# A change to a kernel

A Trainium2 kernel in raw Bass. Each change is traced through the code before it is run; then its result is given, and at the end why.

## The inputs

From the reference program:

~~~python
D_MODEL = 1024
BATCH = 1
SEQ = 512
DEPTH = 1
CHUNK = 64
QBLK = 128
MEM_LEN = 256
EPS = 1e-6
POOL_WIDTH = D_MODEL // 4
POOL_GROUPS = 4
POOL_GDIM = POOL_WIDTH // POOL_GROUPS
POOL_WINDOWS = (2, 4, 8, 16)
RWKV_WIDTH = D_MODEL // 4
RWKV_HEAD = 64
RWKV_HEADS = RWKV_WIDTH // RWKV_HEAD
D_DECAY_LORA = 64
D_AAA_LORA = 64
D_GATE_LORA = 128
RWKV_COLS = 3 * RWKV_WIDTH + D_DECAY_LORA + D_AAA_LORA + D_GATE_LORA
RWKV_SPLITS = tuple(int(i) for i in np.cumsum(
    [RWKV_WIDTH, RWKV_WIDTH, RWKV_WIDTH, D_DECAY_LORA, D_AAA_LORA]))
RWKV_GN_EPS = 64e-5
DIFF_WIDTH = D_MODEL // 2
DIFF_HEADS = 4
DIFF_VDIM = DIFF_WIDTH // DIFF_HEADS
DIFF_QK = DIFF_VDIM // 2
DIFF_COLS = 3 * DIFF_WIDTH
P_IN = POOL_WIDTH + RWKV_COLS + DIFF_COLS
XA_HEADS = 4
XA_HEAD = D_MODEL // XA_HEADS
D_FF = 2816
CONV_W = 3
F32 = jnp.float32
SGU_CHUNK = 128
SGU_GROUPS = 4
SGU_GROUP_DIM = 128
SGU_WIDTH = SGU_GROUPS * SGU_GROUP_DIM
N_HEADS = 8
HEAD_DIM = 64
IDX_HEADS = 8
IDX_DIM = 64
def setup_inputs(seed=0):
    out = dict(first_inputs(seed))
    for name, value in second_inputs(seed + 1).items():
        if name != "x":
            out[name + "_2"] = value
    for name, value in third_inputs(seed + 2).items():
        if name != "x":
            out[name + "_3"] = value
    return out
def setup_inputs(seed=0):
    import zlib
    import numpy as np
    out = dict(_drawn_inputs(seed))
    spreads = {}
    factors = {'xa_norm_g': 4.752, 'mem_norm_g': 3.297, 'xa_q_norm': 3.771, 'xa_k_norm': 4.059}
    for name, (base, spread) in spreads.items():
        noise = np.random.default_rng([zlib.crc32(name.encode()), seed]).standard_normal(out[name].shape)
        drawn = base * np.exp(spread * noise) if base else spread * noise
        out[name] = __import__('jax').numpy.asarray(drawn.astype(out[name].dtype))
    for name, factor in factors.items():
        out[name] = (out[name] * factor).astype(out[name].dtype)
    return out
~~~

## The kernel

This version passes the check below. Parts that the changes do not touch are left out, as marked.

~~~python
from contextlib import ExitStack, contextmanager
import math
import numpy as np
import concourse.bass as bass
from concourse import mybir
F32 = mybir.dt.float32
F32R = mybir.dt.float32r
ALU = mybir.AluOpType
ACT = mybir.ActivationFunctionType
AX = mybir.AxisListType.X
P = 128
D = 1024
# ... lines 13 to 20 left out
CH = 64
NCH = S // CH
HD = 64
C3 = 88
NC3 = T3 // C3
SLOTS = 4
# ... lines 27 to 56 left out
def shape_constants():
# ... lines 58 to 61 left out
    half = HD // 2
    rot = np.zeros((P, P))
    for p in range(P):
        if p % HD < half:
            rot[p + half, p] = -1.0
        else:
            rot[p - half, p] = 1.0
    upper = (i[:, None] <= i[None, :]) * 1.0
    sq = np.concatenate([ident, ones, blk, rot, upper], axis=1)
# ... lines 71 to 83 left out
    win = np.array([2, 4, 8, 16])[(np.arange(256) // 64)]
    recip_count = (1.0 / np.minimum(t[None, :] + 1, win[:, None])).reshape(2, P, S).transpose(1, 0, 2)
    chunk_keep = np.broadcast_to((t % CH != 0) * 1.0, (P, S))
    gdn_keep = np.broadcast_to((np.arange(T3) % C3 != 0) * 1.0, (P, T3))
    j = np.arange(S) - 3 * P
    dist = np.abs(i[:, None] - j[None, :]).astype(np.float64)
    dist[(j[None, :] // 64) > (i[:, None] // 64)] = 1.0e32
    pos = np.arange(S, dtype=np.float32)
# ... lines 92 to 97 stand in the diff
    parts = {"c_square": sq, "c_levels_r": lr, "c_levels_g": lg, "c_recip_count": recip_count,
             "c_chunk_keep": chunk_keep, "c_gdn_keep": gdn_keep, "c_dist": dist, "c_cos": cos, "c_sin": sin,
             "c_causal": causal, "c_causal88": causal88}
    return {k: np.ascontiguousarray(v, dtype=np.float32) for k, v in parts.items()}
class Slabs:
    def __init__(self, nc, ctx, stream, total):
        self.nc = nc
# ... lines 105 to 152 left out
    def refill(self, sp, first, count):
        count = min(count, self.total - SLOTS - first)
        turns = count // SLOTS
        if turns > 1:
            with sp.Fori(0, turns) as turn:
                for j in range(SLOTS):
                    n = first + j
                    sp.wait_ge(self.lo_ready, turn * SLOTS + (n + 1))
                    sp.dma_start(self.ring[:, n % SLOTS:n % SLOTS + 1, :],
                                 self.stream[bass.ds(turn * SLOTS + (n + SLOTS), 1)].rearrange("o p n -> p o n")
                                 ).then_inc(self.loaded[n % SLOTS], 16)
        else:
            turns = 0
        for n in range(first + turns * SLOTS, first + count):
            sp.wait_ge(self.lo_ready, n + 1)
            sp.dma_start(self.ring[:, n % SLOTS, :], self.stream[n + SLOTS]).then_inc(self.loaded[n % SLOTS], 16)
class Feed:
    def __init__(self, K, ctx, steps, rows, shape, norm=None, parts=ROW_PARTS, at=None, split=0):
        self.parts, self.split = parts, split
        self.norm, self.tiles = norm, shape[0] if len(shape) > 1 else 1
        self.nc, self.slabs, self.rows, self.steps, self.n0 = K.nc, K.slabs, rows, steps, K.slabs.n
# ... lines 174 to 180 left out
    def refill(self, sp):
        self.slabs.refill(sp, self.n0 + 1, self.steps)
# ... lines 183 to 232 left out
    nc.tensor.matmul(to, lhsT[0], rhs[0], start=start, stop=False)
    nc.tensor.matmul(to, lhsT[0], rhs[1], start=False, stop=False)
    return nc.tensor.matmul(to, lhsT[1], rhs[0], start=False, stop=stop)
def exact_hi(nc, to, lhsT, rhs, start):
    nc.tensor.matmul(to, lhsT[0], rhs[0], start=start, stop=False)
    nc.tensor.matmul(to, lhsT[1], rhs[0], start=False, stop=False)
def warm(K, bank, count, cols=512):
# ... lines 240 to 243 left out
        self.eng, self.sem, self.n = eng, sem, 0
# ... lines 245 to 248 left out
class Core:
    def __init__(self, nc, ctx, stream, total):
        self.nc, self.ctx = nc, ctx
        self.ps = ctx.enter_context(nc.psum_tensor("ps", [P, 8, 512], F32))
        self.slabs = Slabs(nc, ctx, stream, total)
# ... lines 254 to 259 left out
        self.ident, self.ones, self.blk, self.rot, self.upper = (self.sq[:, n * P:(n + 1) * P] for n in range(5))
# ... lines 261 to 266 left out
    def sem(self, name):
        self.count += 1
        self.in_use.append(self.nc.alloc_semaphore(name=f"{name}_{self.count}"))
        return self.in_use[-1]
# ... lines 271 to 311 left out
    arrived, set_up = K.sem("inputs_arrived"), K.sem("eps_set")
# ... lines 313 to 334 left out
    def __init__(self, K, ctx, src, dst, gain, cols, arrived=None):
        self.arrived = arrived
        self.K, self.src, self.dst, self.gain, (self.lo, self.hi) = K, src, dst, gain, cols
# ... lines 338 to 341 left out
        self.squared, self.added, self.summed, self.rooted, self.inverted, self.spread, self.normed = (
            K.sem(n) for n in ("squared", "added", "summed", "rooted", "inverted", "spread", "normed"))
# ... lines 344 to 346 left out
        K, nc = self.K, self.K.nc
# ... lines 348 to 355 left out
        K, nc = self.K, self.K.nc
# ... lines 357 to 366 left out
        K, nc = self.K, self.K.nc
# ... lines 368 to 383 left out
def norm_stage(K, src, dst, gain, cols, transfers=None):
# ... lines 385 to 402 left out
def residual_norm(K, ctx, gain, cols, arrived=None):
# ... lines 404 to 407 left out
        self.before = filled_before
# ... lines 409 to 415 left out
    def products(self, pe, product, drained=None):
# ... lines 417 to 449 left out
    def product(i, b, start, stop, part=None):
        to, lhsT, rhs = K.ps[:, b, 0:cols], cut(feed.slab(i), b * P, (b + 1) * P), feed.acts(i)
# ... lines 452 to 458 left out
    def __init__(self, K, ctx, gain, n, scale=None, known=False, arrived=None, src=None, like=None, apart=False, at=OPERAND_AT):
        self.K, self.n, self.arrived, self.bias = K, n, arrived, K.eps_col
        self.src = src or (lambda k: K.h[:, k, 0:n])
# ... lines 462 to 478 left out
        K = self.K
        self.gain, self.split, self.known, self.before = gain, split, known, None
        self.hi_ready, self.lo_ready = K.sem("normed_hi_ready"), K.sem("normed_lo_ready")
        self.squared, self.added, self.summed, self.rooted, self.inverted, self.spread, self.scaled = (
            K.sem(f"norm_{name}") for name in ("squared", "added", "summed", "rooted", "inverted", "spread", "scaled"))
    def come_from(self, before):
        self.split, self.before = True, before
# ... lines 486 to 495 left out
        self.K.nc.vector.scalar_tensor_tensor(out=self.lo[:, k], in0=self.shaped(self.src(k)), scalar=self.K.vec(self.gain, k),
                                              in1=self.hi[:, k].bitcast(F32), op0=ALU.mult, op1=ALU.subtract).then_inc(self.lo_ready, 1)
# ... lines 498 to 509 left out
        K = self.K
# ... lines 511 to 515 left out
        K = self.K
# ... lines 517 to 524 left out
        K = self.K
# ... lines 526 to 531 left out
        K = self.K
# ... lines 533 to 544 left out
        self.K.nc.vector.scalar_tensor_tensor(out=self.lo[:, k, META:T3], in0=self.h[:, k, 0:S], scalar=self.gains.both[:, k:k + 1],
                                              in1=self.hi[:, k, META:T3].bitcast(F32), op0=ALU.mult, op1=ALU.subtract).then_inc(self.lo_ready, 1)
# ... lines 547 to 572 left out
        self.K, self.ins, self.meta = K, ins, K.xn[:, :, 0:META]
# ... lines 574 to 577 left out
        K, nc = self.K, self.K.nc
# ... lines 579 to 588 left out
        self.K, self.h, self.to, self.rows, self.factor = K, K.h, K.xn, rows, factor
# ... lines 590 to 592 left out
        self.squared, self.added, self.summed, self.rooted, self.inverted, self.spread, self.kept, self.gained, self.normed = (
            K.sem(f"last_{n}") for n in ("squared", "added", "summed", "rooted", "inverted", "spread", "kept", "gained", "normed"))
# ... lines 595 to 639 left out
    def __init__(self, K, rows, name, tiles, banks, behind=0, early=False, first=0):
        self.K, self.nc, self.slabs, self.rows, self.tiles, self.count = K, K.nc, K.slabs, rows, tiles, tiles + behind
        self.n = rows.n
        self.n0 = K.slabs.n
# ... lines 644 to 646 left out
        self.turns = banks // len(self.halves)
        self.norm_at = 2 if rows.arrived else 1 if early or rows.before or self.turns < 6 else 3
        self.drained = K.sem(f"{name}_drained")
# ... lines 650 to 657 left out
    def sync(self, sp):
        self.slabs.refill(sp, self.n0 + 1, self.count)
# ... lines 660 to 662 left out
        slabs, rows, n = self.slabs, self.rows, self.n0 + i
# ... lines 664 to 701 left out
        rows, slabs = self.rows, self.slabs
# ... lines 703 to 723 left out
        rows, slabs = self.rows, self.slabs
# ... lines 725 to 743 left out
class Ffn(Columns):
    def __init__(self, K, ctx, name, rows, ups, downs, parts=None):
# ... lines 746 to 757 left out
    def tensor(self, pe):
        slabs, rows, nc = self.slabs, self.rows, self.nc
        for i in range(self.ups):
            if i >= self.turns:
                pe.wait_ge(self.drained, i - self.turns + 1)
# ... lines 763 to 804 left out
    def add_residual(self, dve, cols, then=None):
# ... lines 806 to 831 left out
        self.K, self.then = K, then
# ... lines 833 to 838 left out
    def sync(self, sp):
        self.feed.refill(sp)
# ... lines 841 to 855 left out
        K, feed, then = self.K, self.feed, self.then
# ... lines 857 to 866 left out
        self.K, self.minus_lambda, self.ins = K, minus_lambda, ins
# ... lines 868 to 871 left out
        self.arrived, self.summed, self.exped = (K.sem(n) for n in ("lambda_arrived", "lambda_summed", "lambda_exped"))
# ... lines 873 to 887 left out
class Pool:
    STEPS = 10
    def __init__(self, K, w, pool_u, y, ins):
        self.K, self.u, self.y, self.ins, self.w = K, pool_u, y, ins, w
# ... lines 892 to 895 left out
        self.arrived, self.chain = K.sem("pool_arrived"), K.sem("pool_chain")
    def start_product(self):
        self.filled = self.K.sem("pool_filled")
    def sync(self, sp):
        sp.dma_start(self.recip, self.ins["c_recip_count"]).then_inc(self.arrived, 16)
        sp.dma_start(self.w[:], self.ins["pool_w"]).then_inc(self.arrived, 16)
    def step(self, pool, at):
# ... lines 903 to 905 left out
        elif at < 9:
            n, shift = (at - 1) // 2, 1 << (at - 1) // 2
            s = sums[:, n % 2]
            pool.wait_ge(self.chain, at)
# ... lines 910 to 916 left out
        else:
            pool.wait_ge(self.chain, at)
            ins_ = nc.gpsimd.tensor_tensor(diff, diff, self.u[:, :, 16:16 + S], ALU.subtract)
        ins_.then_inc(self.chain, 1)
        pool.wait_ge(self.chain, at + 1)
    def tensor(self, pe):
        K = self.K
# ... lines 924 to 926 left out
        K = self.K
# ... lines 928 to 931 left out
def front_1_stage(K, y, pool_u, z, V, diff_qk, diff_v, dist, minus_lambda, pooled, ins):
    nc = K.nc
    POOL, QK, DV, TILES = 8, 10, 18, 22
    TANH, KK, RK, NORM = 5, 8, 12, 13
# ... lines 936 to 946 left out
    with ExitStack() as local:
        rows = Rows(K, local, "mix_norm_g", S, arrived=K.x_arrived)
        cols = Columns(K, rows, "mix1", TILES, 6)
# ... lines 950 to 956 left out
        drained = cols.drained
# ... lines 958 to 962 left out
        with K.stage() as block:
# ... lines 964 to 981 left out
            def _(pe):
                for i in range(TILES):
                    if cols.turns <= i < DV:
                        pe.wait_ge(drained, i - cols.turns + 1)
# ... lines 986 to 1079 left out
            def _(dve):
                link = Chain(dve, chain)
                def mix(n):
# ... lines 1083 to 1179 left out
    ready, drained = K.sem("turned"), K.sem("turned_out")
# ... lines 1181 to 1198 left out
class LowerBlocks:
    def __init__(self, K, groups, sets, lower, inverse, part, wide, sides, amat, invT, unit):
        self.K, self.nc, self.groups, self.sets = K, K.nc, groups, sets
        self.lower, self.inverse, self.part, self.wide, self.sides = lower, inverse, part, wide, sides
# ... lines 1203 to 1207 left out
    def turned(self, g, n):
# ... lines 1209 to 1245 left out
def rwkv_chunk_stage(K, V, tok, out, ins):
# ... lines 1247 to 1251 left out
    PAIRS, LOTS = 2, 4
    with ExitStack() as local:
# ... lines 1254 to 1257 left out
        lower, inverse, part, wide = (K.buf(local, f"rwkv_lower_{n}", [P, 1, *shape]) for n, shape in (
            ("blocks", (BASE, BASE)), ("inverses", (BASE, BASE)), ("part", (BASE * BASE // 4,)), ("turned", (BASE, SQUARE))))
# ... lines 1260 to 1264 left out
        arrived, zeroed, b_zeroed, a_zeroed, unit_set, chain, a_ready, b_ready, r_ready, placed, ak_masked, rb_masked, w_filled, w_out, zh_filled, turned_h, zh_out, invh_out, dh_filled, low_out, low_ready, x_filled = (K.sem(f"rwkv_{n}") for n in (
            "masks_arrived", "blocks_zeroed", "b_zeroed", "A_zeroed", "unit_set", "chunk_chain", "a_blocks_ready", "b_blocks_ready", "r_blocks_ready",
            "inverses_placed", "ak_masked", "rb_masked", "w_filled", "w_out", "zh_filled", "turned_h", "zh_out", "invh_out", "dh_filled", "low_out", "low_ready", "x_filled"))
        filled, drained, raw_out = ([K.sem(f"rwkv_{n}_{q}") for q in range(PAIRS)] for n in ("pairs_filled", "A_drained", "raw_out"))
        z_filled, z_out, turned, inv_out, d_filled, d_added = ([K.sem(f"rwkv_{n}_{lot}") for lot in range(LOTS)] for n in (
            "z_filled", "z_out", "turned", "inv_out", "d_filled", "d_added"))
        half = [slice(o * CH, (o + 1) * CH) for o in range(2)]
# ... lines 1272 to 1295 left out
        with K.stage() as block:
# ... lines 1297 to 1400 left out
            def _(dve):
# ... lines 1402 to 1406 left out
                for q in range(PAIRS):
                    dve.wait_ge(filled[q], AMAT + 1)
                    for o in range(2):
                        nc.vector.tensor_tensor(blocks(amat, q, o), pair(q, 0)[:, :, half[o]], mask(0), ALU.mult).then_inc(drained[q], 1)
# ... lines 1411 to 1430 left out
            def _(act):
# ... lines 1432 to 1436 left out
                def copy(n, b, to):
                    for q in range(PAIRS):
                        act.wait_ge(filled[q], n + 1)
                        for o in range(2):
                            nc.scalar.activation(to(q, o), pair(q, b)[:, :, half[o]], ACT.Copy).then_inc(raw_out[q], 1)
# ... lines 1442 to 1450 left out
                for lot in range(LOTS):
                    act.wait_ge(z_filled[lot], 1)
                    nc.scalar.activation(of(prod, lot), z_bank(lot), ACT.Copy).then_inc(z_out[lot], 1)
                    act.wait_ge(turned[lot], 1)
# ... lines 1455 to 1470 left out
class Memory:
    SLABS = 16
    def __init__(self, K, ctx, mem, k, v, ins):
        self.K, self.mem, self.k, self.v, self.ins = K, mem, k, v, ins
        self.rows = Rows(K, ctx, "mem_norm_g", MEM, src=mem, arrived=[a for a in (K.sem("mem_arrived_first"), K.sem("mem_arrived_rest")) for _ in range(KT // 2)])
        self.n0 = K.slabs.n
        K.slabs.n += self.SLABS
        self.k_out, self.v_out, self.half_filled = K.sem("xa_k_out"), K.sem("xa_v_out"), K.sem("xa_v_filled")
    def sync(self, sp):
        for j in range(2):
            sp.dma_start(self.mem(4 * j, 4), self.ins["mem"][:, 4 * j:4 * j + 4, :]).then_inc(self.rows.arrived[4 * j], 16)
        self.K.slabs.refill(sp, self.n0 + 1, self.SLABS)
    def bank(self, j):
        return 7 - j % 2
    def product(self, pe, j):
        K, nc, rows, n = self.K, self.K.nc, self.rows, self.n0 + j
# ... lines 1487 to 1497 left out
        else:
            half, step = divmod(j - KT, 4)
            if step == 0:
                pe.wait_ge(self.v_out if half else self.k_out, 2 if half else KT)
# ... lines 1502 to 1515 left out
    def take_values(self, act, half):
        K = self.K
        for t in range(2):
            if t:
                act.wait_ge(K.slabs.used, self.n0 + KT + 4 * half + 4)
            else:
                act.wait_ge(self.half_filled, half + 1)
            K.nc.scalar.activation(self.v[:, t, half * 512:(half + 1) * 512], K.ps[:, 6 + t, :], ACT.Copy, scale=self.rows.rstd[:, t:t + 1]).then_inc(self.v_out, 1)
def rwkv_scan_stage(K, V, tok, mats, y, memory):
# ... lines 1525 to 1529 left out
    with ExitStack() as local:
# ... lines 1531 to 1535 left out
        u_filled, u_ready, s_filled, s_ready, y_filled, y_out, chain, cleared = (K.sem(n) for n in (
# ... lines 1537 to 1539 left out
        half = [slice(o * HD, (o + 1) * HD) for o in range(2)]
# ... lines 1541 to 1546 left out
        with K.stage() as block:
# ... lines 1548 to 1621 left out
            def _(dve):
# ... lines 1623 to 1625 left out
                for c in range(NCH):
# ... lines 1627 to 1640 left out
                    for q in range(PAIRS):
                        for o in range(2):
                            nc.vector.scalar_tensor_tensor(out=state[half[o], (c + 1) % 2, q, half[o]], in0=pairs(P, 2 + c % 2, P)[half[o], q, half[o]],
                                                           scalar=p_end[half[o], q, c:c + 1], in1=kept[half[o], q, :], op0=ALU.mult, op1=ALU.add).then_inc(s_ready, 1)
# ... lines 1645 to 1690 left out
def head_norm_stage(K, groups, beside, jobs, tile_rows, tile_count):
# ... lines 1692 to 1702 left out
    with ExitStack() as local:
# ... lines 1704 to 1716 left out
        turned, even_out, odd_out = K.sem("tok_turned"), K.sem("tok_even_out"), K.sem("tok_odd_out")
# ... lines 1718 to 1723 left out
        def take(e, n):
            src, place, t0, k = lots[n]
            e.wait_ge(turned, n + 1)
# ... lines 1727 to 1734 left out
        with K.stage() as block:
            @block.tensor
            def _(pe):
                def turn(n):
# ... lines 1739 to 1743 left out
                    last.then_inc(turned, 1)
# ... lines 1745 to 1839 left out
def attention_stage(K, units, rows, scores, value, place, bias=None, diagonal=None, parts=1, ramp=False, minus_lambda=None, width=HD, value_rows=None, first=None, late=None, woven=None, paired=False, depth=2):
# ... lines 1841 to 1855 left out
    with ExitStack() as local:
# ... lines 1857 to 1862 left out
        padded, spread, scored, maxed, exped, inverted, p_ready, turned, pT_out, o_filled, o_out, chain = (K.sem(n) for n in (
# ... lines 1864 to 1874 left out
        with K.stage() as block:
# ... lines 1876 to 1879 left out
            def _(pe):
# ... lines 1881 to 1891 left out
                def transposes(u):
# ... lines 1893 to 1903 left out
                    last.then_inc(turned, 1)
# ... lines 1905 to 1980 left out
            def _(act):
                def exps(u):
                    keys = units[u][2] * rows
                    if u >= KEEP:
                        act.wait_ge(turned, u - KEEP + 1)
# ... lines 1986 to 1990 left out
                def turned_out(u):
                    kt = units[u][2]
                    act.wait_ge(turned, u + 1)
# ... lines 1994 to 2084 left out
class LateNorm:
    COLS = P
    def __init__(self, K, root, tiles, from_unit):
        self.K, self.root, self.from_unit = K, root, from_unit
        self.pieces = []
        for n, kind, x, width in tiles:
            self.pieces += [(n, lo, None, kind, x, width) for lo in range(0, width, self.COLS)]
            self.pieces += [(n, 0, j, kind, x, width) for j in range(2)]
        self.applied = K.sem("late_applied")
    def vector(self, dve, link, u):
# ... lines 2095 to 2097 left out
        n, lo, j, kind, x, width = self.pieces[u]
# ... lines 2099 to 2101 left out
        else:
            nc.vector.scalar_tensor_tensor(out=x[:, j, :], in0=x[:, j, :], scalar=self.K.vec(f"xa_{kind}_norm", j), in1=self.root[:, n, 0:width],
# ... lines 2104 to 2107 left out
def cross_front_stage(K, rows, q, k, y, root):
# ... lines 2109 to 2113 left out
    place = {lane: n for n, lane in enumerate(line)}
    with ExitStack() as local:
# ... lines 2116 to 2125 left out
        with K.stage() as block:
# ... lines 2127 to 2131 left out
            def _(pe):
# ... lines 2133 to 2143 left out
                for i in range(TILES):
                    if i >= cols.turns:
                        pe.wait_ge(drained, i - cols.turns + 1)
# ... lines 2147 to 2181 left out
            def _(dve):
                def norm(lane):
                    n, (kind, h) = place[lane], lane
# ... lines 2185 to 2189 left out
                    for j in range(2):
                        ins_ = nc.vector.scalar_tensor_tensor(out=x[:, j, :], in0=x[:, j, :], scalar=K.vec(f"xa_{kind}_norm", j), in1=at, op0=ALU.mult, op1=ALU.mult)
# ... lines 2192 to 2219 left out
def conv_ffn_1(K, rows, y, then):
    nc = K.nc
    with ExitStack() as local:
# ... lines 2223 to 2229 left out
        conv, gelu, chain, multiplied = (K.sem(n) for n in ("conv_done", "gelu_done", "conv_chain", "ffn_multiplied"))
        with K.stage() as block:
# ... lines 2232 to 2254 left out
            def _(dve):
                link = Chain(dve, chain)
# ... lines 2257 to 2294 left out
def block_2_slabs(a):
# ... lines 2296 to 2301 left out
    parts.append(columns_slabs(a["w_ff_in_2"], range(0, FF2, P)))
# ... lines 2303 to 2342 left out
        nc.gpsimd.tensor_tensor(vg[:, c, :], vg[:, c, :], self.ln[:, 1, :], ALU.add).then_inc(self.normed, 1)
def front_2_stage(K, sgu, rows, u, vg, q, v, k, k_odd, qi, ki, wi, scores, spare, ins):
    nc = K.nc
    IDX, QI, VG, KK, QQ, UU, VV, SLABS = 0, 1, 5, 9, 13, 17, 21, 25
    LOGITS, heads = 11, 8
    roped_tiles = [(ki[0:HD, 0, :], HD)] + [(x[:, t, :], P) for x in (qi, k, q) for t in range(4)]
    KEYS = 5
    ROT = [6, 7, 8, 9, 10, 11, 12, 13, 14, 15, 16, 17, 18]
# ... lines 2351 to 2358 stand in the diff
    line = [lane for group in lanes for lane in group]
    place = {lane: n for n, lane in enumerate(line)}
    table, part, relu = spare[:, 0:2, :], spare[:, 2:4, :], spare[:, 4:6, :]
    wide_w = spare[:, 6, :]
    with ExitStack() as local:
# ... lines 2364 to 2372 stand in the diff
        def lane_bank(lane):
            return K.ps[:, 6 + place[lane] % 2, :]
        def free(e, lane):
            if place[lane] < 2:
# ... lines 2377 to 2387 stand in the diff
                sp.dma_start(table[:, 0, :], ins["c_cos"]).then_inc(arrived, 16)
# ... lines 2389 to 2407 stand in the diff
                        last.then_inc(weights_turned, 1)
                    elif kind == "logit":
                        i, h = 1 + n // heads, n % heads
                        pe.wait_ge(roped, 5)
                        pe.wait_ge(key_twice, 1)
                        nc.tensor.matmul(to[:, 0:keys(n)], qi[:, h // 2, i * P:(i + 1) * P], ki[:, h % 2, 0:keys(n)], start=True, stop=True).then_inc(logit_filled, 1)
                    else:
# ... lines 2415 to 2418 left out
                for i in range(SLABS):
                    def beside(kt, i=i):
                        at = {1: 0, 3: 1, 5: 2, 7: 3}.get(kt, 9)
                        if at < len(lanes[i]):
                            lane_work(lanes[i][at])
# ... lines 2424 to 2432 left out
                    if VG <= j < KK:
                        pe.wait_ge(taken, j - VG + 1)
                    elif j >= 0:
# ... lines 2436 to 2438 left out
            def _(act):
                def take(to, j, filled, first, func):
# ... lines 2441 to 2444 left out
                    nc.scalar.activation(to[:, j - first, :], K.ps[:, bank(j), :], func, scale=rows.rstd[:, j - first:j - first + 1]).then_inc(taken, 1)
                cols.start_hi(act)
                for i in range(SLABS):
                    for kind, n in lanes[i]:
                        if kind == "weights":
                            act.wait_ge(weights_turned, 1)
                            nc.scalar.activation(wi[:].rearrange("p i h -> p (i h)"), lane_bank((kind, n))[:, 0:32], ACT.Copy,
                                                 scale=float(64.0 ** -0.5 * 8.0 ** -0.5)).then_inc(weights_out, 1)
                        if kind == "logit":
                            act.wait_ge(logit_filled, n + 1)
                            if n >= 2:
                                act.wait_ge(summed, n - 1)
                            nc.scalar.activation(relu[:, n % 2, 0:keys(n)], lane_bank((kind, n))[:, 0:keys(n)], ACT.Relu).then_inc(relued, 1)
                    cols.ahead_hi(act, i)
                    if i == 7:
                        act.wait_ge(roped, 1)
                        act.wait_ge(keys_cleared, 2)
                        nc.scalar.activation(ki[HD:P, 1, :], ki[0:HD, 0, :], ACT.Copy).then_inc(key_twice, 1)
# ... lines 2463 to 2465 left out
                    if 0 <= i - ROT[KEYS] - 1 < 4:
                        t = i - ROT[KEYS] - 1
                        act.wait_ge(roped, KEYS + t + 1)
                        nc.scalar.activation(k_odd[HD:P, t, :], k[HD:P, t, :], ACT.Copy).then_inc(keys_parted, 1)
                    if i == 13:
                        sgu.root(act)
                    if UU < i <= UU + 4:
                        t = i - UU - 1
                        act.wait_ge(drained, UU - 4 + t + 1)
                        nc.scalar.activation(u[:, t, :], u[:, t, :], ACT.Gelu_apprx_tanh).then_inc(gelu_done, 1)
                for j in range(VV, SLABS):
                    take(v, j, v_filled, VV, ACT.Copy)
            @block.vector
            def _(dve):
                link = Chain(dve, chain)
                def rope(n):
                    x, size = roped_tiles[n]
                    dve.wait_ge(cos_done, n + 1)
                    dve.wait_ge(rot_out, n + 1)
                    nc.vector.tensor_tensor(x, x, part[0:size, n % 2, :], ALU.add).then_inc(roped, 1)
# ... lines 2486 to 2500 stand in the diff
                            dve.wait_ge(weights_out, 1)
                            if h == 0:
                                ins_ = nc.vector.tensor_scalar(sc, relu[:, n % 2, 0:keys(n)], wi[:, row, 0:1], None, ALU.mult)
                            else:
                                dve.wait_ge(summed, n)
                                ins_ = nc.vector.scalar_tensor_tensor(out=sc, in0=relu[:, n % 2, 0:keys(n)], scalar=wi[:, row, h:h + 1], in1=sc, op0=ALU.mult, op1=ALU.add)
                            ins_.then_inc(summed, 1)
# ... lines 2508 to 2510 left out
                        elif kind == "mix":
                            dve.wait_ge(mix_filled, n + 1)
                            dve.wait_ge(roped, len(roped_tiles))
                            if n >= 2:
                                dve.wait_ge(multiplied, n - 1)
                            nc.vector.tensor_tensor(part[:, n % 2, :], src, sgu.b[:, n, :], ALU.add).then_inc(mix_out, 1)
                    if not (VG <= i < KK or i >= VV):
                        cols.done(dve, i)
                        src = K.ps[:, bank(i), :]
                        if i == IDX:
                            nc.vector.tensor_tensor(wide_w[HD:HD + 8], src[HD:HD + 8], rows.scale[HD:HD + 8], ALU.mult).then_inc(weights_in, 1)
                            nc.vector.tensor_tensor(ki[0:HD, 0, :], src[0:HD], rows.scale[0:HD], ALU.mult).then_inc(drained, 1)
                        elif QQ <= i < UU:
                            nc.vector.scalar_tensor_tensor(out=q[:, i - QQ, :], in0=src, scalar=HD ** -0.5, in1=rows.scale, op0=ALU.mult, op1=ALU.mult).then_inc(drained, 1)
                        else:
# ... lines 2526 to 2534 stand in the diff
                    if i == 13:
                        sgu.invert(dve, link)
                    if 14 <= i < 18:
                        sgu.centre(dve, i - 14)
            @block.gpsimd
            def _(pool):
                nc.gpsimd.memset(ki[HD:P, 0, :], 0.0).then_inc(keys_cleared, 1)
                pool.wait_ge(keys_cleared, 1)
                nc.gpsimd.memset(ki[0:HD, 1, :], 0.0).then_inc(keys_cleared, 1)
                pool.wait_ge(keys_cleared, 2)
                rows.add(pool)
                pool.wait_ge(rows.added, KT - 1)
                nc.gpsimd.memset(k_odd[0:HD], 0.0).then_inc(keys_cleared, 1)
# ... lines 2548 to 2554 stand in the diff
                    if n >= len(roped_tiles) - 4:
                        sgu.gain(pool, n - len(roped_tiles) + 4)
                pool.wait_ge(sgu.normed, 4)
                pool.wait_ge(keys_parted, 4)
                nc.gpsimd.memset(k[HD:P], 0.0).then_inc(keys_cleared, 1)
                pool.wait_ge(keys_cleared, 4)
                for g in range(4):
                    pool.wait_ge(mix_out, g + 1)
                    pool.wait_ge(gelu_done, g + 1)
                    nc.gpsimd.tensor_tensor(u[:, g, :], u[:, g, :], part[:, g % 2, :], ALU.mult).then_inc(multiplied, 1)
LATE_GATES = 2
def gates_select_stage(K, rows, gate, scores, mask, spare, ins):
# ... lines 2567 to 2569 left out
    with ExitStack() as local:
# ... lines 2571 to 2576 left out
        arrived, chain = K.sem("causal_arrived"), K.sem("select_chain")
        with K.stage() as block:
# ... lines 2579 to 2583 left out
            def _(pe):
                for i in range(TILES):
                    if i >= cols.turns:
                        pe.wait_ge(drained, i - cols.turns + 1)
# ... lines 2588 to 2602 left out
            def _(dve):
                link = Chain(dve, chain)
# ... lines 2605 to 2631 left out
class WovenMerge:
    BANKS, FIRST, SLABS, KS = (1, 3), 4, 4, 4
    def __init__(self, K, room, x, gate, merged):
        self.K, self.x, self.gate, self.merged = K, x, gate, merged
        self.n0 = K.slabs.n
        K.slabs.n += self.SLABS
# ... lines 2638 to 2641 left out
    def sync(self, sp):
        self.K.slabs.refill(sp, self.n0 + 1, self.SLABS)
# ... lines 2644 to 2661 left out
    def scalar(self, act, n):
        if n < self.KS:
            self.K.nc.scalar.activation(self.hi[:, n], self.x[:, n, :], ACT.Copy).then_inc(self.hi_ready, 1)
        for i in range(2, self.SLABS + 2):
# ... lines 2666 to 2676 left out
    def vector(self, dve, n):
# ... lines 2678 to 2683 left out
        for i in range(2, self.SLABS + 2):
# ... lines 2685 to 2691 left out
def merge_stage(K, yb, gate, merged):
    nc = K.nc
    filled, gated, late = K.sem("merge_filled"), K.sem("merge_gated"), K.sem("merge_late_gates")
    with ExitStack() as local:
# ... lines 2696 to 2701 left out
        with K.stage() as block:
            @block.sync
            def _(sp):
                feed.refill(sp)
# ... lines 2706 to 2739 left out
    def sync(self, sp):
        self.out.sync(sp)
        self.ffn.sync(sp)
# ... lines 2743 to 2780 left out
def block_2_mixer(K, rows, y, ins):
    with ExitStack() as mix:
        yb, u = y[:, 0:4, :], y[:, 4:8, :]
        q, v, k, k_odd, qi = (K.buf(mix, n, [P, 4, S]) for n in ("dsa_q", "dsa_v", "dsa_k", "dsa_k_odd", "index_q"))
        wi = K.buf(mix, "index_weights", [P, 4, 8])
        more = K.buf(mix, "branch_gates", [P, 4, S])
# ... lines 2787 to 2876 left out
def mix_in_3_stage(K, network, fq, fk, fv, gin, wide_heads, causal, scale, factor, ins):
# ... lines 2878 to 2880 left out
    (arrived, padded, ones_set, conv, done, chain, raw_ready, squared, summed, rooted, inverted, normed, turned, turned_out, q_drained, q_scaled, rows_arrived, zeroed) = (K.sem(n) for n in (
        "tables_arrived", "fox_padded", "fox_zeroed", "gdn_conv_done", "gdn_silu_done", "mix3_chain", "heads_raw", "gdn_squared", "gdn_summed",
        "gdn_rooted", "gdn_inverted", "gdn_normed", "fv_turned", "fv_out", "fox_q_drained", "fox_q_scaled", "fox_rows_arrived", "fox_k_zeroed"))
    with ExitStack() as local:
# ... lines 2885 to 2899 left out
        with K.stage() as block:
# ... lines 2901 to 2917 left out
            def _(pe):
# ... lines 2919 to 2926 left out
                def turns(f):
# ... lines 2928 to 2934 left out
                    last.then_inc(turned, 1)
# ... lines 2936 to 2955 left out
            def _(act):
# ... lines 2957 to 2972 left out
                for i in range(TILES):
# ... lines 2974 to 2996 left out
                    if TURN <= i < TURN + 4:
                        f = i - TURN
                        act.wait_ge(turned, f + 1)
# ... lines 3000 to 3012 left out
            def _(dve):
# ... lines 3014 to 3018 left out
                for i in range(TILES):
# ... lines 3020 to 3038 left out
                    elif i < FQ:
# ... lines 3040 to 3042 left out
                        if f >= 2:
                            dve.wait_ge(turned, f - 1)
# ... lines 3045 to 3096 left out
def gate_3_stage(K, rows, yf, yg, gates, merge_rows):
# ... lines 3098 to 3104 left out
    with ExitStack() as local:
# ... lines 3106 to 3113 left out
        with K.stage() as block:
# ... lines 3115 to 3118 left out
            def _(pe):
# ... lines 3120 to 3131 left out
                for i in range(TILES):
                    if i >= cols.turns:
                        pe.wait_ge(cols.drained, i - cols.turns + 1)
# ... lines 3135 to 3190 left out
def gdn_rates_stage(K, wide_heads, q, q0, tok, last_decay, k_wide, zeroed, keys, values, rooms, ins):
# ... lines 3192 to 3196 left out
    SPREADS, FIRST = 2 * QUAD, 4
    with ExitStack() as local:
        turned, turned_out, spread, chain, q_filled, q_out, last_in, picked, cleared, tiles_turned, tiles_out = (K.sem(n) for n in (
# ... lines 3200 to 3207 left out
        with K.stage() as block:
# ... lines 3209 to 3213 left out
            def _(pe):
# ... lines 3215 to 3224 left out
                last.then_inc(turned, 1)
# ... lines 3226 to 3242 left out
            def _(dve):
                link = Chain(dve, chain)
                nc.vector.tensor_copy(last_sum[:], wide_heads[:, 2, :].rearrange("h (c i) -> h c i", i=C3)[:, :, C3 - 1]).then_inc(last_in, 1)
                dve.wait_ge(turned, 1)
# ... lines 3247 to 3303 left out
LOTS = 2 * NC3
UNITS, GROUPS, SPREAD = QUAD * LOTS, 3, 3
# ... lines 3306 to 3321 left out
def gdn_chunk_stage(K, gin, wide_heads, tok, k_tok, v_tok, out, rooms, state):
# ... lines 3323 to 3330 left out
    with ExitStack() as local:
        chain = K.sem("gdn_chain")
# ... lines 3333 to 3336 left out
        masked, turned, inv_out, z_filled, z_out, d_filled, d_added, x_filled, x_out = ([K.sem(f"gdn_{n}_{r}") for r in range(SPREAD)] for n in (
# ... lines 3338 to 3381 left out
        with K.stage() as block:
            @block.tensor
            def _(pe):
# ... lines 3385 to 3408 left out
                def step(n, l, second):
# ... lines 3410 to 3429 left out
                    last.then_inc(turned[r], 1)
# ... lines 3431 to 3452 left out
                for g in range(GROUPS):
# ... lines 3454 to 3458 left out
                    last.then_inc(taken, 1)
# ... lines 3460 to 3469 left out
            def _(dve):
# ... lines 3471 to 3491 left out
                for g in range(GROUPS):
                    dve.wait_ge(taken, g + 1)
# ... lines 3494 to 3591 left out
def gdn_scan_stage(K, mats, k_tail, q0, last_decay, y, gate_rows, state, rooms):
# ... lines 3593 to 3595 left out
    with ExitStack() as local:
# ... lines 3597 to 3600 left out
        v_filled, v_ready, s_filled, s_ready, y_filled, y_out, chain = (K.sem(n) for n in (
            "gdn_v_filled", "gdn_v_ready", "gdn_s_filled", "gdn_s_ready", "gdn_y_filled", "gdn_y_out", "gdn_scan_chain"))
        hi_ready = K.sem("gate_rows_hi_ready")
        half = [slice(o * HD, (o + 1) * HD) for o in range(2)]
# ... lines 3605 to 3662 left out
def merge_3_stage(K, yf, yg, gates, merge_rows, merged):
    nc = K.nc
    filled, drained, gated = K.sem("merge3_filled"), K.sem("merge3_drained"), K.sem("merge3_gated")
    with ExitStack() as local:
# ... lines 3667 to 3673 left out
        def taken(e, g, b):
# ... lines 3675 to 3719 left out
    def sync(self, sp):
        self.feed.refill(sp)
# ... lines 3722 to 3818 left out
    def sync(self, sp):
        for m, n in self.SP_STORES:
            sp.wait_ge(self.normed, m + n)
            sp.dma_start(self.out[:, m:m + n, :], self.ffn.hidden[:, m:m + n, :]).then_inc(self.stored, 16)
        sp.wait_ge(self.stored, 16 * (len(self.SP_STORES) + len(self.ACT_STORES)))
def conv_ffn_3(K, rows, out):
    nc = K.nc
    with ExitStack() as local:
# ... lines 3827 to 3833 left out
        conv, silu, chain, multiplied = (K.sem(n) for n in ("conv3_done", "silu_done", "conv3_chain", "ffn3_multiplied"))
# ... lines 3835 to 4038 left out
~~~

## The check

Each version is built for the chip and then run in the instruction-level simulator with its race detector on. The run must end, and the outputs must be finite and agree with the reference within bounds. A version can fail by a data race, a semaphore race, a deadlock, NaN or inf, wrong values, a read of memory that it has not written, or a refusal by the build. The simulator fills memory that was never written with NaN and refuses most reads of bytes that still belong to an earlier tile.

## Change 1, to the kernel above

~~~diff
--- before.py
+++ after.py
@@ -92,6 +92,7 @@
     inv = np.float32(10000.0) ** (-np.arange(0, HD, 2, dtype=np.float32) / np.float32(HD))
     ang = (pos[None, :] * inv[:, None]).astype(np.float32)
     cos, sin = (np.tile(f(ang), (4, 1)) for f in (np.cos, np.sin))
+    sin = np.where(i[:, None] % HD < half, -sin, sin)
     causal = np.where(i[None, :] <= i[:, None], 0.0, NEG)
     causal88 = np.zeros((P, 2 * C3))
     causal88[:C3, :C3] = np.where(np.arange(C3)[None, :] <= np.arange(C3)[:, None], 0.0, NEG)
@@ -2351,8 +2352,7 @@
     lanes = [[] for _ in range(SLABS)]
     for n in range(3 * heads):
         lanes[LOGITS + n // 2].append(("logit", n))
-    for n, i in enumerate(ROT):
-        lanes[i].append(("rot", n))
+    turns = {i: n for n, i in enumerate(ROT)}
     lanes[ROT[0]].append(("weights", 0))
     for g in range(4):
         lanes[19 + (g + 1) // 2].append(("mix", g))
@@ -2364,9 +2364,9 @@
         cols = Columns(K, rows, "front2", SLABS, 6)
         causal = K.buf(local, "causal", [P, P])
         drained = cols.drained
-        (arrived, turned, rot_out, cos_done, roped, chain, weights_in, weights_turned, weights_out, key_twice, keys_cleared, keys_parted, logit_filled, relued, summed, gelu_done, taken,
+        (arrived, landed, rot_out, cos_done, roped, chain, weights_in, weights_turned, weights_out, key_twice, keys_cleared, keys_parted, logit_filled, relued, summed, gelu_done, taken,
          mix_filled, mix_out, multiplied, vg_filled, v_filled) = (K.sem(n) for n in (
-            "front2_arrived", "rope_turned", "rope_part", "rope_cos", "roped", "front2_chain", "weights_in", "weights_turned", "weights_out", "key_twice", "keys_cleared", "keys_parted", "logits_filled", "relued",
+            "front2_arrived", "rope_landed", "rope_part", "rope_cos", "roped", "front2_chain", "weights_in", "weights_turned", "weights_out", "key_twice", "keys_cleared", "keys_parted", "logits_filled", "relued",
             "logits_summed", "gelu_done", "token_major_out", "sgu_filled", "sgu_added", "sgu_done", "vg_filled", "dsa_v_filled"))
         def bank(j):
             return j % 6
@@ -2377,11 +2377,13 @@
                 e.wait_ge(rows.scaled, 1)
                 return
             kind, n = line[place[lane] - 2]
-            e.wait_ge({"rot": rot_out, "weights": weights_out, "logit": relued, "mix": mix_out}[kind], n + 1)
+            e.wait_ge({"weights": weights_out, "logit": relued, "mix": mix_out}[kind], n + 1)
         def keys(n):
             return (2 + n // heads) * P
         def feature_turn(j):
             return j if j < VG else j - 4
+        def parts_landed(n):
+            return 16 * (2 + 4 * n)
         with K.stage() as block:
             @block.sync
             def _(sp):
@@ -2389,19 +2391,25 @@
                 sp.dma_start(table[:, 1, :], ins["c_sin"]).then_inc(arrived, 16)
                 sp.dma_start(causal[:], ins["c_causal"]).then_inc(arrived, 16)
                 sgu.load(sp)
-                cols.sync(sp)
+                half = HD // 2
+                for i in range(SLABS):
+                    if i in turns:
+                        n = turns[i]
+                        x, size = roped_tiles[n]
+                        sp.wait_ge(drained, n + 1)
+                        if n >= 2:
+                            sp.wait_ge(roped, n - 1)
+                        for p in range(0, size, HD):
+                            sp.dma_start(part[p:p + half, n % 2, :], x[p + half:p + HD]).then_inc(landed, 16)
+                            sp.dma_start(part[p + half:p + HD, n % 2, :], x[p:p + half]).then_inc(landed, 16)
+                    K.slabs.refill(sp, cols.n0 + 1 + i, 1)
             @block.tensor
             def _(pe):
                 def lane_work(lane):
                     kind, n = lane
                     to = lane_bank(lane)
                     free(pe, lane)
-                    if kind == "rot":
-                        x, size = roped_tiles[n]
-                        pe.wait_ge(arrived, 48)
-                        pe.wait_ge(drained, 1 + n)
-                        nc.tensor.matmul(to[0:size], K.rot[0:size, 0:size], x, start=True, stop=True).then_inc(turned, 1)
-                    elif kind == "weights":
+                    if kind == "weights":
                         pe.wait_ge(weights_in, 1)
                         for i in range(4):
                             last = nc.tensor.transpose(to[:, i * 8:(i + 1) * 8], wide_w[HD:HD + 8, i * P:(i + 1) * P], K.ident[HD:HD + 8, HD:HD + 8])
@@ -2486,15 +2494,14 @@
                 cols.start_lo(dve)
                 dve.wait_ge(arrived, 48)
                 for i in range(SLABS):
+                    if i in turns:
+                        n = turns[i]
+                        size = roped_tiles[n][1]
+                        dve.wait_ge(landed, parts_landed(n))
+                        nc.vector.tensor_tensor(part[0:size, n % 2, :], part[0:size, n % 2, :], table[0:size, 1, :], ALU.mult).then_inc(rot_out, 1)
                     for kind, n in lanes[i]:
                         src = lane_bank((kind, n))
-                        if kind == "rot":
-                            size = roped_tiles[n][1]
-                            dve.wait_ge(turned, n + 1)
-                            if n >= 2:
-                                dve.wait_ge(roped, n - 1)
-                            nc.vector.tensor_tensor(part[0:size, n % 2, :], src[0:size], table[0:size, 1, :], ALU.mult).then_inc(rot_out, 1)
-                        elif kind == "logit":
+                        if kind == "logit":
                             row, h = 1 + n // heads, n % heads
                             sc = scores[row][:]
                             dve.wait_ge(relued, n + 1)
@@ -2526,9 +2533,8 @@
                             to = qi[:, i - QI, :] if i < VG else k[:, i - KK, :] if i < QQ else u[:, i - UU, :]
                             nc.vector.tensor_tensor(to, src, rows.scale, ALU.mult).then_inc(drained, 1)
                     cols.ahead_lo(dve, i)
-                    for kind, n in lanes[i]:
-                        if kind == "rot":
-                            rope(n)
+                    if i in turns:
+                        rope(turns[i])
                     if 9 <= i < 13:
                         dve.wait_ge(taken, i - 8)
                         sgu.take_moments(dve, link, i - 9)
@@ -2548,7 +2554,7 @@
                 pool.wait_ge(keys_cleared, 3)
                 pool.wait_ge(arrived, 48)
                 for n, (x, size) in enumerate(roped_tiles):
-                    pool.wait_ge(turned, n + 1)
+                    pool.wait_ge(landed, parts_landed(n))
                     if n:
                         pool.wait_ge(cos_done, n)
                     nc.gpsimd.tensor_tensor(x, x, table[0:size, 0, :], ALU.mult).then_inc(cos_done, 1)
~~~

### Trace

1. Hunks in order.
   - `shape_constants`: `sin` negated where `i % HD < half`.
   - `lanes`: "rot" lanes go; `turns` maps 6..18 to tiles 0..12. The places, and so banks 6 and 7, shift.
   - Semaphores: `turned` becomes `landed`.
   - `free`: the "rot" entry goes. `parts_landed(n) = 16*(2+4n)` is new.
   - Sync: `cols.sync` becomes a loop of 25 one-slab refills, with SBUF to SBUF DMAs into `part` between them.
   - Tensor: the rot matmul and its waits on `arrived` and `drained` go.
   - Vector: the sine product reads `part` in place, behind `landed`.
   - Vector: `rope` is called from `turns`.
   - Pool: waits on `landed` instead of `turned`.

2. Arithmetic. The old matrix has `rot[p + half, p] = -1.0` for low p, so the product was -x[p+32] there and x[p-32] in the high half. The new copies put x[p+32] in the low half and x[p-32] in the high half, and the sign moved into `sin`. `ang` is (32, 512), tiled to (128, 512); the mask is (128, 1). The values agree. The only printed load of `c_sin` is in this stage; other uses are not visible.

3. Operands. Tile 0 is `ki[0:HD, 0, :]` with size 64, giving two DMAs. The other tiles have size 128, giving four. Each is a [32, 512] copy whose partitions come from dim 0. `x` fed a matmul and `part` fed vector adds, and both appear as plain buffers. `part[0:size]` and `table[0:size]` both start at partition 0. The copies write every byte that the product reads.

4. Counts. Tile 0 gives 32, tile 1 gives 96, tile 12 gives 32 + 12*64 = 800 = 16*50. `parts_landed` matches each total.

5. Data order on `x`. SP waits `drained` n+1: tile 0 at vector turn 0, tiles 1 to 4 at turns 1 to 4, tile 5 (`k` tile 0) at turn 9 for turn 11, tile 12 at turn 16 for turn 18. Pool overwrites `x` after `landed`, and `rope` waits `cos_done` and `rot_out`. If the count means what it says, the DMA reads precede the pool write.

6. Order on `part`. Tile n writes slot n%2 after `sp.wait_ge(roped, n - 1)`, so rope(n-2), the slot's last reader, has finished. The mix lanes write `part` only after `roped` reaches 13. This closes with the `roped` wait.

7. Banks. The line is now weights (place 0, bank 6), logit 0 (place 1, bank 7), logit 1 (bank 6, behind `weights_out` 1), logit 2 (bank 7, behind `relued` 1). Places 0 and 1 wait `rows.scaled`. For logit 5 at turn 13, PE needs `relued` 4; Act's logit 3 needs `summed` 2 from vector turn 11. At turn 19, mix 0 needs `relued` 17, as before. Each bank reuse names the evacuation two lanes back.

8. Waits removed with the matmul. PE lost `arrived` 48 (the cos, sin and causal tables), none of which the remaining printed lanes read. The `drained` wait guarded only the rot operand; logits wait `roped` 5 and `key_twice`.

9. Refills. With count 1, `turns` is 0 and one DMA is issued behind `lo_ready >= n0+1+i+1`. Twenty-five calls cover n0+1 to n0+25, as before. SP's extra waits need rope(n-2) at vector turn ROT[n]-2, and drains that are also earlier. No cycle appears.

10. Can the wait `landed >= 32` be met by other increments than tile 0's? Tile 1's four DMAs use the same semaphore. SP issues them after: tile 0's issue, the refill at i = 6, and `drained` 2 (vector turn 1). For n = 1 there is no `roped` wait. Only the refill's `lo_ready >= n0+8` could hold SP back, so it matters which vector turn makes slab n0+7's low part.

11. The body of `ahead_lo` is left out. If turn i makes slab i+1, slab 7 comes at the end of turn 6, after the vector wait on `landed` 32, and tile 1 would be ordered behind it. If turn i makes slab i+2, slab 7 comes at the end of turn 5, before that wait. The printed `WovenMerge` runs `for i in range(2, self.SLABS + 2)` in both its scalar and vector parts, with a refill from n0+1 as well: the work there runs two ahead. In this stage, except at turns 5 to 8 and 21 to 24, `ahead_lo(dve, i)` follows `cols.done(dve, i)`, so making slab i+1 there would leave PE idle at each of those other turns. Both point to i+2.

12. Under i+2, `lo_ready` n0+8 is given at vector turn 5. SP then issues tile 1 while tile 0's two copies may be in flight. The Trainium skill's DMA page says completion is not FIFO per issuing engine, and that with two DMAs in flight on one semaphore, the later one's early increments can fill the earlier one's count. So 32 can be reached by one tile 0 copy plus tile 1 increments. Vector would read an unfinished half of `part`, and pool would scale `ki` before it was copied.

13. A middle trip: tile 6 at SP turn 12 needs `roped` 5 (ropes 0 to 4), `drained` 7 (turn 10) and `lo_ready` n0+13, which is slab 12 from vector turn 10. Vector's wait for tile 5, `landed` 352, is at turn 11. Nothing orders it before tile 6's increments. The last pair, 11 and 12, is the same: `roped` 11 proves only tile 10.

14. Weighing. Arithmetic, part slots, lane banks and refills hold. The fault is the single `landed` semaphore shared by consecutive tiles, with intermediate thresholds. The `roped` wait leaves two tiles in flight, and the refill wait orders them only if the low splits run one slab ahead. A detector would be expected to report the wait before any wrong value shows. The remaining doubt is the unseen `ahead_lo`. The forecast is a semaphore race.

Verdict before the run: it fails with a semaphore race (chance of passing: 30 in 100).

### Result

The version failed with a semaphore race.

~~~text
SemaphoreRace: SP (I-8446) increments semaphore 209:rope_landed_327 from 32 to 48 and is not ordered after Pool (I-9877)'s wait for it >= 32, which can be met by SP (I-8441) (incremented it to 16), SP (I-8442) (incremented it to 32) and also by SP (I-8442) (incremented it to 32) and this update: on hardware the wait may pass after either.
~~~

## Why change 1 failed

Another version passed the same check. Against the failing version:

~~~diff
--- before.py
+++ after.py
@@ -2364,9 +2364,9 @@
         cols = Columns(K, rows, "front2", SLABS, 6)
         causal = K.buf(local, "causal", [P, P])
         drained = cols.drained
-        (arrived, landed, rot_out, cos_done, roped, chain, weights_in, weights_turned, weights_out, key_twice, keys_cleared, keys_parted, logit_filled, relued, summed, gelu_done, taken,
+        (arrived, rot_out, cos_done, roped, chain, weights_in, weights_turned, weights_out, key_twice, keys_cleared, keys_parted, logit_filled, relued, summed, gelu_done, taken,
          mix_filled, mix_out, multiplied, vg_filled, v_filled) = (K.sem(n) for n in (
-            "front2_arrived", "rope_landed", "rope_part", "rope_cos", "roped", "front2_chain", "weights_in", "weights_turned", "weights_out", "key_twice", "keys_cleared", "keys_parted", "logits_filled", "relued",
+            "front2_arrived", "rope_part", "rope_cos", "roped", "front2_chain", "weights_in", "weights_turned", "weights_out", "key_twice", "keys_cleared", "keys_parted", "logits_filled", "relued",
             "logits_summed", "gelu_done", "token_major_out", "sgu_filled", "sgu_added", "sgu_done", "vg_filled", "dsa_v_filled"))
         def bank(j):
             return j % 6
@@ -2382,8 +2382,9 @@
             return (2 + n // heads) * P
         def feature_turn(j):
             return j if j < VG else j - 4
+        landed = [K.sem(f"rope_landed_{n}") for n in range(2)]
         def parts_landed(n):
-            return 16 * (2 + 4 * n)
+            return 16 * (4 * (n // 2 + 1) - (0 if n % 2 else 2))
         with K.stage() as block:
             @block.sync
             def _(sp):
@@ -2400,8 +2401,8 @@
                         if n >= 2:
                             sp.wait_ge(roped, n - 1)
                         for p in range(0, size, HD):
-                            sp.dma_start(part[p:p + half, n % 2, :], x[p + half:p + HD]).then_inc(landed, 16)
-                            sp.dma_start(part[p + half:p + HD, n % 2, :], x[p:p + half]).then_inc(landed, 16)
+                            sp.dma_start(part[p:p + half, n % 2, :], x[p + half:p + HD]).then_inc(landed[n % 2], 16)
+                            sp.dma_start(part[p + half:p + HD, n % 2, :], x[p:p + half]).then_inc(landed[n % 2], 16)
                     K.slabs.refill(sp, cols.n0 + 1 + i, 1)
             @block.tensor
             def _(pe):
@@ -2497,7 +2498,7 @@
                     if i in turns:
                         n = turns[i]
                         size = roped_tiles[n][1]
-                        dve.wait_ge(landed, parts_landed(n))
+                        dve.wait_ge(landed[n % 2], parts_landed(n))
                         nc.vector.tensor_tensor(part[0:size, n % 2, :], part[0:size, n % 2, :], table[0:size, 1, :], ALU.mult).then_inc(rot_out, 1)
                     for kind, n in lanes[i]:
                         src = lane_bank((kind, n))
@@ -2554,7 +2555,7 @@
                 pool.wait_ge(keys_cleared, 3)
                 pool.wait_ge(arrived, 48)
                 for n, (x, size) in enumerate(roped_tiles):
-                    pool.wait_ge(landed, parts_landed(n))
+                    pool.wait_ge(landed[n % 2], parts_landed(n))
                     if n:
                         pool.wait_ge(cos_done, n)
                     nc.gpsimd.tensor_tensor(x, x, table[0:size, 0, :], ALU.mult).then_inc(cos_done, 1)
~~~

Tile 0 and tile 1 add to one semaphore, `landed`. Tile 0's two copies bring it to 16 and 32 (I-8441, I-8442). Tile 0 has only these two copies, so I-8446, which goes from 32 to 48, is tile 1's first copy. Pool's `pool.wait_ge(landed, parts_landed(n))` with n = 0 asks for 32.

Before tile 1's copies SP passes only the refill's `lo_ready` wait and `sp.wait_ge(drained, n + 1)`. `if n >= 2:` excludes tile 1 from the `roped` wait, and later tiles wait only for the rope two tiles back. So 32 can be made up partly of tile 1's increments.

The deciding rule stands in the message and in the Trainium skill's DMA page: two DMAs in flight on one semaphore can fill each other's count.

The repair is `landed = [K.sem(f"rope_landed_{n}") for n in range(2)]`, with `landed[n % 2]` at every increment and wait. Thresholds become 32, 96, ... 416 for even tiles and 64, 128, ... 384 for odd ones. The next tile of the same parity waits `roped`, and that rope follows `cos_done` and `rot_out`, hence both engines' waits. This cures the fault.

By that page a chip could be harmed too: Pool could scale `x` or Vector read `part` before the copies land. No chip run was made.

The trace in hindsight. Step 12 decided it, with step 10 naming tile 1's copies as the foreign increments.

Step 11 holds where it says that with slab i+1 "tile 1 would be ordered behind it", that is, behind Vector's wait for 32. Step 11 does not name Pool's wait, the one in the message. Only tile 0's two copies could have met Vector's wait in that case, so both would have landed before tile 1 was issued, and tile 1's increments could not help to meet Pool's wait either.

Step 14 holds for the same reason: "the refill wait orders them only if the low splits run one slab ahead".

Steps 11 to 13 leaned on a guess about the left-out `ahead_lo`. The message lets I-8442 and I-8446 meet the wait without I-8441, which fits slab i+2 and not slab i+1, but the body of `ahead_lo` is not printed.

To carry over. When DMAs of successive tiles share a semaphore with intermediate thresholds, check that the next tile's first increment is ordered after each wait for the earlier tile's count, or after all of the earlier tile's increments have arrived, through a wait that only those can meet. Program order on the issuing engine is not enough.
